# A change to a kernel

A Trainium2 kernel in raw Bass. Each change is traced through the code before it is run; then its result is given, and at the end why.

## The inputs

From the reference program:

~~~python
D_MODEL = 2048
BATCH = 1
SEQ = 256
DEPTH = 2
N_A_LAYERS = DEPTH // 2
N_B_LAYERS = DEPTH - N_A_LAYERS
SSM_WIDTH = D_MODEL // 2
SSM_GROUP = 16
SSM_GROUPS = SSM_WIDTH // SSM_GROUP
SSM_STATE = 64
DT_MIN = 0.001
DT_MAX = 0.1
N_HEADS = 16
HEAD_DIM = 128
N_KV_HEADS = 4
HEADS_PER_KV = N_HEADS // N_KV_HEADS
ATTN_WIDTH = N_HEADS * HEAD_DIM
KV_WIDTH = N_KV_HEADS * HEAD_DIM
N_BRANCH = 3
CMP_BLOCK = 32
CMP_STRIDE = 16
SEL_BLOCK = 64
N_SELECT = 16
WINDOW = 512
Q_BLOCK = 64
B_IN_WIDTH = ATTN_WIDTH * (1 + N_BRANCH) + N_BRANCH * N_HEADS
LN_EPS = 1e-5
DEEPNORM_ALPHA = (2 * DEPTH) ** 0.25
DEEPNORM_BETA = (8 * DEPTH) ** -0.25
MASK_VALUE = -1e30
FORCE_SCORE = 1e6
DEPTH_2 = 1
DIFF_WIDTH = D_MODEL // 2
SB_WIDTH = D_MODEL - DIFF_WIDTH
DIFF_QK_DIM = 64
DIFF_V_DIM = 2 * DIFF_QK_DIM
DIFF_HEADS = DIFF_WIDTH // DIFF_V_DIM
SB_HEAD_DIM = 128
SB_HEADS = SB_WIDTH // SB_HEAD_DIM
D_FF = 4 * D_MODEL
ROPE_THETA = 500000.0
ROPE_FRACTION_DEN = 4
BLOCK_Q = 128
def setup_inputs(seed=0):
    out = dict(first_inputs(seed))
    for name, value in second_inputs(seed + 1).items():
        if name != "x":
            out[name + "_2"] = value
    return out
def setup_inputs(seed=0):
    import zlib
    import numpy as np
    out = dict(_drawn_inputs(seed))
    spreads = {}
    factors = {'a_lam_re': 64.0,
     'a_b_re': 3.596,
     'a_b_im': 3.661,
     'a_c_re': 3.674,
     'a_c_im': 3.496,
     'a_b_glu': 38.178,
     'cmp_pos_k': 61.542,
     'cmp_pos_v': 8.0,
     'lambda_q1_2': 8.0,
     'lambda_k1_2': 8.0}
    for name, (base, spread) in spreads.items():
        noise = np.random.default_rng([zlib.crc32(name.encode()), seed]).standard_normal(out[name].shape)
        drawn = base * np.exp(spread * noise) if base else spread * noise
        out[name] = jnp.asarray(drawn.astype(out[name].dtype))
    for name, factor in factors.items():
        out[name] = (out[name] * factor).astype(out[name].dtype)
    return out
~~~

## The kernel

This version passes the check below. Parts that the changes do not touch are left out, as marked.

~~~python
import math
import numpy as np
import concourse.bass as bass
from concourse import mybir
F32 = mybir.dt.float32
F32R = mybir.dt.float32r
ALU = mybir.AluOpType
ACT = mybir.ActivationFunctionType
AX_X = mybir.AxisListType.X
P = 128
TOK = 256
NT = TOK // P
DM = 2048
KT = DM // P
COLS = 512
SLOTS = 8
SPLIT = 4
# ... lines 18 to 21 left out
PH, NB = 4, TOK // 4
QST = NST // 4
HEADS, KVH, HD = 16, 4, 128
NCMP, CSTRIDE, CBLOCK = 15, 16, 32
# ... lines 26 to 40 left out
U_AIN, U_GLU, U_AOUT, U_KV, U_NSA = 0, 4, 5, 7, 14
U_BOUT, U_QKV, U_WOUT, U_MLP = 30, 34, 46, 50
G_AIN, G_GLU, G_AOUT, G_KV, G_NSA = 0, 4, 6, 10, 16
# ... lines 44 to 53 left out
class Steps:
    def __init__(self, eng, sem):
        self.eng, self.sem, self.base, self.n = eng, sem, 0, 0
    def inc(self, ins):
        ins.then_inc(self.sem, 1)
        self.n += 1
        return self.base + self.n
    def wait(self, value=None):
        self.eng.wait_ge(self.sem, self.base + self.n if value is None else value)
    def link(self, ins):
        self.inc(ins)
        self.wait()
_CONST = {}
# ... lines 67 to 73 left out
def constants():
    c = np.zeros((P, CONST_W), np.float32)
    def put(name, value):
        at, width = _CONST[name]
# ... lines 78 to 88 left out
    pos = np.arange(TOK, dtype=np.float32)
# ... lines 90 to 102 left out
    valid = (n * CSTRIDE + CBLOCK - 1 <= t) & (n < NCMP)
# ... lines 104 to 107 left out
def build(nc, ins, out):
    from contextlib import ExitStack
    ctx = ExitStack()
    base = 16640
    top = [base]
    def at(name, shape, dt, offset):
        return nc.alloc_sbuf_tensor_at(name, shape, dt, offset=offset)
    def sem(name):
# ... lines 116 to 123 stand in the diff
    HH = at("h_high", [P, KT, TOK], F32R, base + 112 * K1)
    HL = at("h_low", [P, KT, TOK], F32R, base + 128 * K1)
    placed = {}
    def region(start, limit):
        place = [start]
        def take(name, shape, dt=F32):
            size = int(np.prod(shape[1:])) * 4
            t = at(name, shape, dt, base + place[0])
            placed[name] = base + place[0]
# ... lines 133 to 136 left out
    END = 207 * K1 + 500
    small = region(144 * K1, 157 * K1)
    CST = small("constants", [P, CONST_W])
    PR = small("param_rows", [P, 2, P])
    PT = small("param_cols", [P, 2, P])
    TMP = small("transposed_tmp", [P, 2, 2, TOK])
    def const(name):
        a, w = _CONST[name]
        return CST[:, a:a + w]
    ID = const("ident")
# ... lines 147 to 159 left out
    YT = ssm("y_cols", [P, CB, TOK])
# ... lines 161 to 173 left out
    BBC = at("b_powers_compact", [P, 2, QST, PH, 16], F32, placed["z_cols"] + 4 * K1)
    CXC = at("c_powers_compact", [P, 3, 2, QST, 16], F32, placed["z_cols"])
    BASE = at("rotation_base", [P, 2, NST, 16], F32, placed["transposed_tmp"])
    XF = [at("x_cols0", [P, KT // 2, TOK], F32, placed["u_cols"]), at("x_cols1", [P, KT // 2, TOK], F32, base + 112 * K1)]
    CX = [at(f"c_powers{i}", [P, PH, 2, QST, 2, 16], F32, base + (96 + 8 * i) * K1) for i in range(2)]
    GL = at("g_low", [P, CB, TOK], F32R, base + 96 * K1)
    core = region(112 * K1, 144 * K1)
# ... lines 181 to 184 left out
    BB = core("b_powers", [P, 2, QST, PH, 2, 16])
    CC = core("c_compact", [P, 2, NST, 16])
    kv = region(157 * K1, END)
    KS = kv("k_slc_cols", [P, KVH, TOK])
    KW = kv("k_win_cols", [P, KVH, TOK])
    VS = kv("v_slc_rows", [P, NT, COLS])
    VW = kv("v_win_rows", [P, NT, COLS])
    KC = kv("k_cmp_cols", [P, 16, KVH])
# ... lines 193 to 201 stand in the diff
    OB = nsa("branch_out", [P, 3, NT, COLS])
    ZB = nsa("z_tmp", [P, NT, COLS])
    QT = nsa("q_cols", [P, 4, TOK])
    PB_ = nsa("probs", [P, 2, 384])
    PTB = nsa("probs_cols", [P, 2, 384])
    CP = nsa("cmp_probs", [P, 2, 4, 16])
    GATE = nsa("gates", [P, NT, GATES])
    NM = nsa("neg_max", [P, 2, 8])
    RS = nsa("row_sum", [P, 2, 8])
# ... lines 211 to 213 left out
    GT = at("gate_cols", [P, TOK], F32, placed["probs"])
    GW = at("gate_w", [P, KT, GATES], F32, base + kv_end)
    GWS = [at("gate_w_high", [P, KT, GATES], F32R, base + kv_end + 3 * K1),
           at("gate_w_low", [P, KT, GATES], F32R, base + kv_end + 6 * K1)]
    HN = at("normed_rows", [P, NT, DM], F32, base + 173 * K1)
    GB2 = at("gain_bias", [P, 2, DM], F32, base + 181 * K1)
    SQR = at("row_squares_out", [P, COLS], F32, base + 203 * K1)
# ... lines 221 to 234 left out
    SM = att("head_small", [P, 2, 24])
# ... lines 236 to 244 left out
    ACC = [ctx.enter_context(nc.psum_tensor(f"acc{i}", [P, NT, COLS], F32)) for i in range(2)]
    BANKS = [ctx.enter_context(nc.psum_tensor(f"banks{i}", [P, 2, COLS], F32)) for i in range(2)]
    BK = [BANKS[i // 2][:, i % 2, :] for i in range(4)]
# ... lines 248 to 251 left out
    slot_used = sem("slot_used")
    acc_free = sem("acc_free")
    act_part = sem("act_part")
# ... lines 255 to 270 left out
    tab_dve, tab_act = sem("tab_dve"), sem("tab_act")
    zeroed = sem("zeroed")
    glu_bias = sem("glu_bias")
    ring_full, ring_read = sem("ring_full"), sem("ring_read")
    bb_ready, cx_first, cx_ready = sem("bb_ready"), sem("cx_first"), sem("cx_ready")
    bb_spread, cx_spread = sem("bb_spread"), sem("cx_spread")
    diag_ready, decay_ready = sem("diag_ready"), sem("decay_ready")
# ... lines 278 to 283 stand in the diff
    s_full, nm_ready, p_ready = sem("s_full"), sem("nm_ready"), sem("p_ready")
    t_full, pt_ready, o_full, o_read = sem("t_full"), sem("pt_ready"), sem("o_full"), sem("o_read")
    z_tanh, z_used = sem("z_tanh"), sem("z_used")
    rot_raw, rot_full = sem("rot_raw"), sem("rot_full")
    a_full, b_full, c_full = sem("a_full"), sem("b_full"), sem("c_full")
    a_dve, a_act, w_dve = sem("a_dve"), sem("a_act"), sem("w_dve")
    b_act, ss_act, ms_dve, r_pool, on_dve = sem("b_act"), sem("ss_act"), sem("ms_dve"), sem("r_pool"), sem("on_dve")
# ... lines 291 to 324 left out
    def _(sp):
        def slot(unit, s, src, view=None):
            if isinstance(unit, int) and unit == U_AIN + 1:
                sp.wait_ge(slot_used, s + 1)
# ... lines 329 to 331 left out
            sp.dma_start(dst, src).then_inc(raw_in[s], 16)
        def unit_wide(unit, w, col0, row0=0):
# ... lines 334 to 353 left out
        def u_phases(q):
            sp.wait_ge(acc_free, q // 2 + 1)
# ... lines 356 to 374 left out
        sp.wait_ge(slot_used, SLOTS * (U_GLU + 1))
        sp.dma_start(X[:, :, :], x_in).then_inc(x_loaded, 16)
        unit_half(U_AOUT + 1, A_OUT, 2 * COLS)
        for u, c in enumerate(KV_COL):
# ... lines 379 to 381 left out
            for s in range(SLOTS):
                w1 = ins["cmp_w1_k" if s < 4 else "cmp_w1_v"]
                src = w1[bass.ds(1024 * (s % 4), 1024), :].rearrange("(i d) e -> d i e", d=HD)
# ... lines 385 to 394 left out
        for n in range(12):
            half, kind = divmod(n, 6)
# ... lines 397 to 410 left out
    def _(pe):
        def tick(tau, s, mode, pair, kt, start, stop, xh, xl):
            k = s % SPLIT
            pe.wait_ge(lo_ready, tau + 1)
            for j in range(2):
                first, last = start and j == 0, stop and j == 1
                for n, (xa, wa) in enumerate(((xh, WH), (xh, WL), (xl, WH))):
# ... lines 418 to 421 left out
                    else:
                        for m in range(4):
                            ins_ = nc.tensor.matmul(ACC[pair][:, m // 2, (m % 2) * TOK:(m % 2 + 1) * TOK],
                                                    wa[:, k, j, m * P:(m + 1) * P], xa[:, kt + j, :],
                                                    start=first and n == 0 and m % 2 == 0, stop=last and n == 2,
                                                    skip_group_check=True)
            ins_.then_inc(slot_used, 1)
        def gemm(unit, group, mode, xh=XH, xl=XL, ready=None, extras=None, s0=0, s1=SLOTS, kt0=0, parity=None):
            g2 = group if parity is None else parity
            if group >= 2:
                pe.wait_ge(acc_free, group - 1)
            for s in range(s0, s1):
                if ready is not None:
                    ready(s)
                tick(unit * SLOTS + s, s, mode, g2 % 2, kt0 + 2 * (s - s0), s == s0, s == s1 - 1, xh, xl)
                if extras is not None:
                    extras(s)
        def tiles_apart(unit, pair, kt0, start, xh, xl):
            for t in range(NT):
                for s in range(SPLIT, SLOTS):
# ... lines 442 to 449 left out
                    if t:
                        ins_.then_inc(slot_used, 1)
                if t == 0:
                    ins_.then_inc(tile_full, 1)
        def tile_turn(first, n, rows=0):
# ... lines 455 to 457 left out
            pe.wait_ge(tile_rows, rows + 4 * t + b + 1)
# ... lines 459 to 461 left out
        def keep_busy(group, n):
            pe.wait_ge(acc_free, group - 1)
# ... lines 464 to 471 left out
        def transposes(first, rows, ready=None, i0=0, i1=8):
# ... lines 473 to 487 left out
        def whole_tick(s):
            pe.wait_ge(raw_in[s], 16)
            pe.wait_ge(tr_tmp, TR_X + s + 1)
            for j in range(2):
                kt = 2 * s + j
                for m in range(4):
                    ins_ = nc.tensor.matmul(ACC[0][:, m // 2, (m % 2) * TOK:(m % 2 + 1) * TOK], RAW[:, s, j, m * P:(m + 1) * P],
                                            XF[kt // 8][:, kt % 8, :], start=kt == 0 and m % 2 == 0, stop=kt == KT - 1,
                                            skip_group_check=True)
            ins_.then_inc(slot_used, 1)
        pe.wait_ge(const_in, 16)
        x_turn(0)
        def params_turn(n):
# ... lines 501 to 504 left out
            nc.tensor.transpose(ACC[1][:, n, 0:P], PR[:, 1 - n, :], ID).then_inc(params_full, 1)
# ... lines 506 to 509 left out
        def c_turn(n):
# ... lines 511 to 515 left out
            for ri in range(2):
                for cb in range(4):
                    for w in range(2):
                        pick = ID.rearrange("p (s w c) -> p s w c", w=2, c=16)[:, :, w, :]
# ... lines 520 to 522 left out
        def b_turn(q):
            pe.wait_ge(bb_spread, q + 1)
            for n in range(4):
                bank = ring(b_fill(q, n))
                for j in range(4):
                    rows = BB[:, j % 2, 2 * n + j // 2, :, :, :].rearrange("p k w c -> p (k w c)")
                    ins_ = nc.tensor.transpose(bank[:, j * P:(j + 1) * P], rows, ID)
                ins_.then_inc(ring_full, 1)
        def u_turn():
            bank = ring(u_fill())
            pe.wait_ge(acc_free, 1)
# ... lines 534 to 640 left out
        for n, (c, k) in enumerate(GLU_ORDER):
            if k == 0:
                pe.wait_ge(acc_free, G_GLU + c - 1)
# ... lines 644 to 647 left out
        for c in range(3):
            gemm(U_AOUT + c // 2, G_AOUT + c, "rows", HH, HL, s0=4 * (c % 2), s1=4 * (c % 2) + 4, kt0=CB,
                 ready=lambda s, c=c: pe.wait_ge(h_ready, 4 + s + 1) if c == 0 else None)
        pe.wait_ge(acc_free, G_AOUT + 2)
        tiles_apart(U_AOUT + 1, (G_AOUT + 3) % 2, CB, True, HH, HL)
        for n in range(6):
            if n == 4:
                keep_busy(G_KV, 7)
            tile_turn(TR_X1, n)
        keep_busy(G_KV, 4)
# ... lines 658 to 660 left out
        gemm(U_KV, G_KV, "cols", ready=tiles_ready(TR_X1), extras=later_turns)
        gemm(U_KV + 1, G_KV + 1, "cols")
        gemm(U_KV + 2, G_KV + 2, "cols")
        pe.wait_ge(comp_dve, 2)
        for kv_ in range(2):
            for s4 in range(4):
                s = 4 * kv_ + s4
# ... lines 668 to 683 stand in the diff
            ins_ = nc.tensor.matmul(BK[1][0:NCMP, h * HD:(h + 1) * HD], HC[:, 1, 0:NCMP, h], W2[:, 1, :],
                                    start=True, stop=True)
        ins_.then_inc(comp_full, 1)
# ... lines 687 to 693 stand in the diff
                                        start=kt == 0 and n == 0, stop=kt == KT - 1 and n == 2)
        ins_.then_inc(gate_full, 1)
        gemm(U_NSA, G_NSA, "cols")
        pe.wait_ge(gate_tanh, 1)
        pe.wait_ge(ln_cols_in, 32)
        nc.tensor.transpose(BK[2][:, P:P + 32], PR[0:32, 1, :], ID[0:32, 0:32])
        for t in range(NT):
            ins_ = nc.tensor.transpose(BK[2][:, t * GATES:(t + 1) * GATES], GT[0:GATES, t * P:(t + 1) * P], ID[0:GATES, 0:GATES])
        ins_.then_inc(gate_full, 1)
        def rows_turn(g):
            pe.wait_ge(rows_ready, g + 1)
            for i in range(2):
                for j in range(2):
                    for t in range(NT):
                        h = 2 * i + j
                        ins_ = nc.tensor.transpose(BK[i][:, (j * NT + t) * P:(j * NT + t + 1) * P],
                                                   YB[:, t, h * P:(h + 1) * P], ID)
                ins_.then_inc(tr_full, 1)
        def group(g, more):
            def scores(n):
                if n == 0:
                    pe.wait_ge(acc_free, g * 4 + (G_NSA + 1))
# ... lines 716 to 774 left out
        for u in range(3):
            gemm(U_BOUT + u, G_BOUT + u, "rows", HH, HL,
                 ready=(lambda s: pe.wait_ge(split_done, TR_Y + s + 1)) if u == 0 else None,
                 extras=(lambda s: rows_turn(3) if s == 2 else None) if u == 0 else None)
        pe.wait_ge(acc_free, G_BOUT + 2)
# ... lines 780 to 790 left out
                ins_ = nc.tensor.matmul(BK[3][:, t_ * P:(t_ + 1) * P], const("ones"), RD[:, t_, :], start=True, stop=True)
# ... lines 792 to 800 left out
        def diff_scores(n):
            h = n % 4
            if h == 0:
                pe.wait_ge(acc_free, G_QKV + 6 * (n // 4) + 3)
# ... lines 805 to 844 left out
        def sb_scores(n):
            h = n % 4
            if h == 0:
                pe.wait_ge(acc_free, G_QKV + 6 * (n // 4) + 6)
# ... lines 849 to 853 left out
        def sb_sums(n):
# ... lines 855 to 859 left out
            nc.tensor.matmul(BK[1][:, P:TOK], const("ones"), c[:, TOK:384], start=False, stop=True,
                             skip_group_check=True).then_inc(sb_summed, 1)
# ... lines 862 to 898 left out
        def residual_turns(chunk):
            pe.wait_ge(acc_free, G_WOUT + chunk + 1)
# ... lines 901 to 922 left out
        def wide(unit, free, pairs, ready=None, extras=None):
# ... lines 924 to 941 left out
        def quarter(q, first, last):
            g0 = q * 8 + G_MLP
            for j in range(4):
                wide(q * 8 + (U_MLP + j), (g0 - 1, g0) if j == 0 else (g0 + (j - 1), g0 + (j - 1)), (0, 1) if j % 2 == 0 else (2, 3),
                     ready=split_ready(TR_H2) if first and j == 0 else None,
                     extras=(lambda s: residual_turns(3) if s == 0 else None) if first and j == 0 else None)
# ... lines 948 to 960 left out
    def _(act):
# ... lines 962 to 972 left out
        def unit(base_=0, first=None, extras=None, ticks=SLOTS):
            for s in range(ticks):
                high(base_)
                if s == 0 and first is not None:
                    first()
                if extras is not None:
                    extras(s)
        def done(ticks, base_=0):
            act.wait_ge(slot_used, base_ + ticks)
# ... lines 982 to 986 left out
        rows = [(PR[0:32, 1, :], ins["a_lam_re"][0].rearrange("(s w) p -> s (w p)", w=2)),
# ... lines 988 to 990 left out
        for dst, src in rows:
# ... lines 992 to 1045 left out
        def b_copy(q):
            for n in range(4):
# ... lines 1048 to 1050 left out
                nc.scalar.activation(BT[:, 2 * n:2 * n + 2, :, :].rearrange("p s r n -> p (s r n)"), bank[:, :], ACT.Copy).then_inc(ring_read, 1)
        def u_turned():
            bank = filled(u_fill())
            nc.scalar.activation(UP[0][:, :, :].rearrange("p s n -> p (s n)"), bank[:, :], ACT.Copy).then_inc(ring_read, 1)
        def bu_copy(q):
            if q:
                act.wait_ge(inputs_read, q)
            for ri in range(2):
                bank = filled(bu_fill(q, ri))
                nc.scalar.activation(BU[:, ri, :, :].rearrange("p s n -> p (s n)"), bank[:, :], ACT.Copy).then_inc(ring_read, 1)
# ... lines 1061 to 1077 left out
        def decay(q):
            if q >= 2:
                act.wait_ge(scanned, q - 1)
            nc.scalar.activation(DECAY[:, q % 2, :, 1:NB], SP[:, 6, 8 * q:8 * q + 8].unsqueeze(2).to_broadcast([P, QST, NB - 1]),
                                 ACT.Copy).then_inc(decay_ready, 1)
        def u_copy(au):
# ... lines 1084 to 1089 left out
            ins_.then_inc(acc_free, 1)
        def z_epilogue(zu):
            for b in range(2):
                if b == 0:
                    done(SLOTS * (zu + 3))
                nc.scalar.activation(ZT[:, 4 * zu + 2 * b:4 * zu + 2 * b + 2, :].rearrange("p m t -> p (m t)"),
                                     ACC[zu][:, b, :], ACT.Tanh, scale=0.5).then_inc(act_part, 1)
        def gelu(q):
            act.wait_ge(y_full, q + 1)
            nc.scalar.activation(YT[:, 2 * q:2 * q + 2, :].rearrange("p m t -> p (m t)"), BK[3][:, :], ACT.Gelu_apprx_tanh).then_inc(gelu_done, 1)
        def beside(tau):
            if tau == 0:
                params_copy(1, 1)
                act.wait_ge(params_done, 1)
                nc.scalar.activation(SP[:, 0, :], PT[:, 1, 64:96], ACT.Exp).then_inc(tab_act, 1)
# ... lines 1105 to 1199 left out
        for c in range(2):
# ... lines 1201 to 1203 left out
            for m in range(4):
                bias = PT[:, 0, 72 + 4 * c + m:73 + 4 * c + m]
                if c == 0 and m == 0:
                    act.wait_ge(glu_bias, 1)
                nc.scalar.activation(ACC[c][:, m // 2, (m % 2) * TOK:(m % 2 + 1) * TOK], ACC[c][:, m // 2, (m % 2) * TOK:(m % 2 + 1) * TOK],
                                     ACT.Tanh, scale=0.5, bias=bias).then_inc(act_part, 1)
# ... lines 1210 to 1212 left out
        def tile_turned(first, m, row, gain, bias):
# ... lines 1214 to 1217 left out
            for kt in range(k0, k0 + width):
                j = kt - k0
                ins_ = nc.scalar.activation(TMP[:, m % 2, :, :].rearrange("p j t -> p (j t)")[:, j * P:(j + 1) * P],
                                            BK[k0 // 4][:, kt % 4 * P:(kt % 4 + 1) * P], ACT.Identity,
                                            scale=PT[:, row, gain + kt:gain + kt + 1], bias=PT[:, row, bias + kt:bias + kt + 1])
            ins_.then_inc(tr_tmp, 1)
        for m in range(9):
            tile_turned(TR_X1, m, 0, 0, 16)
            if m in (4, 6, 7):
                high(0)
        def half_copy(unit_, group, dst, scale=1.0):
            done(SLOTS * (unit_ + 1))
            nc.scalar.activation(dst, ACC[group % 2][:, 0, :], ACT.Copy, scale=scale).then_inc(act_part, 1)
# ... lines 1231 to 1249 stand in the diff
        act.wait_ge(gate_full, 1)
        nc.scalar.activation(GT[0:GATES, :], BK[3][0:GATES, 0:TOK], ACT.Tanh, scale=0.5).then_inc(gate_tanh, 1)
        def rows_copy(g):
            for i in range(2):
                m = g * 2 + (TR_Y + i)
                act.wait_ge(tr_full, m + 1)
                act.wait_ge(split_done, m - 1)
                nc.scalar.activation(TMP[:, i, :, :], BK[i].rearrange("p (j t) -> p j t", j=2)[:, :, :], ACT.Copy).then_inc(tr_tmp, 1)
        def group(g, more, base_):
            def probs(n):
# ... lines 1260 to 1265 left out
                for t in range(NT):
                    lo, w = (0, P) if t == 0 else (P, TOK)
                    ins_ = nc.scalar.activation(PB_[:, n % 2, lo:lo + w], BK[n % 2][:, lo:lo + w], ACT.Exp,
                                                bias=NM[:, n % 2, t:t + 1], accum_out=RS[:, n % 2, t:t + 1])
                ins_.then_inc(p_ready, 1)
            def turned_probs(n):
# ... lines 1272 to 1274 left out
                if n < 2:
                    nc.scalar.activation(PTC[0:16, n, :], BK[2][0:16, :], ACT.Copy).then_inc(pt_ready, 1)
                else:
                    nc.scalar.activation(PTB[:, n % 2, :], BK[2][:, 0:384], ACT.Copy).then_inc(pt_ready, 1)
            def z_tanh_(j):
                act.wait_ge(slot_used, g * 32 + SLOTS * (U_NSA + 2 + j))
                if j:
                    act.wait_ge(z_used, g * 3 + j)
                for t in range(NT):
                    nc.scalar.activation(ZB[:, t, :], ACC[(1 + j) % 2][:, t, :], ACT.Tanh, scale=0.5).then_inc(z_tanh, 1)
# ... lines 1285 to 1298 left out
        def q_epilogue(g):
            act.wait_ge(slot_used, g * 32 + SLOTS * (U_NSA + 5))
            nc.scalar.activation(flat(QT[:, 0:2, :]), ACC[0][:, 0, :], ACT.Copy, scale=HD ** -0.5).then_inc(act_part, 1)
        done(SLOTS * (U_NSA + 1))
        nc.scalar.activation(flat(QT[:, 0:2, :]), ACC[0][:, 0, :], ACT.Copy, scale=HD ** -0.5).then_inc(act_part, 1)
# ... lines 1304 to 1359 left out
        def second_stage(kind, j, i):
            for h in range(4):
                n = 4 * j + h
                order = 8 * j + (0 if kind == "diff" else 4) + h
                if kind == "diff":
                    if i == 4 * h:
                        for m in range(2):
# ... lines 1367 to 1370 left out
                            for t in range(NT):
                                lo, w = (0, P) if t == 0 else (P, TOK)
                                ins_ = nc.scalar.activation(dst[:, n % 2, lo:lo + w], BK[m][:, lo:lo + w], ACT.Exp,
                                                            bias=SM[:, n % 2, 2 * m + t:2 * m + t + 1],
                                                            accum_out=SM[:, n % 2, 4 + 2 * m + t:5 + 2 * m + t])
                            ins_.then_inc(a_act, 1)
                    if i == 4 * h + 2:
# ... lines 1378 to 1380 left out
                        nc.scalar.activation(PT2[:, n % 2, :], BK[2][:, 0:384], ACT.Copy).then_inc(b_act, 1)
# ... lines 1382 to 1385 left out
                else:
                    if i == 4 * h:
# ... lines 1388 to 1391 left out
                        nc.scalar.activation(a, a, ACT.Ln, bias=1.0).then_inc(sb_act, 1)
# ... lines 1393 to 1432 left out
        for ticks, chunks in ((7, (0, 1)), (8, (2,)), (4, ())):
# ... lines 1434 to 1436 left out
            for c in chunks:
                act.wait_ge(acc_free, G_WOUT + c + 1)
# ... lines 1439 to 1441 left out
        def hidden(q, j):
            act.wait_ge(slot_used, q * 64 + SLOTS * (U_MLP + j + 1))
            for b in range(2):
                if j:
                    act.wait_ge(hid_dve, q * 8 + (2 * j - 1 + b))
                nc.scalar.activation(SUM[:, b, :].rearrange("p (m t) -> p m t", m=2), halves(j, b)[:, :, 1, :], ACT.Copy).then_inc(hid_part, 1)
            for b in range(2):
                act.wait_ge(hid_dve, q * 8 + (2 * j + b + 1))
                kt = 4 * j + 2 * b
                nc.scalar.activation(flat(HH[:, kt:kt + 2, :]), HID[:, b, :], ACT.Copy).then_inc(hid_high, 1)
        def quarter(q, base_, last, extras=None):
            for j in range(8):
                ticks = SLOTS - LEAD if last and j == 7 else SLOTS
                unit(base_, first=(lambda j=j: hidden(q, j - 1)) if 1 <= j <= 4 else None, ticks=ticks,
                     extras=extras if j == 0 else None)
                if last and j >= 5:
                    act.wait_ge(acc_free, G_MLP + 24 + j)
# ... lines 1459 to 1478 left out
    def _(v):
        steps = Steps(v, dve_steps)
        seen = [SLOTS]
        V = nc.vector
# ... lines 1483 to 1490 left out
        def unit(base_=0, first=None, extras=None, ticks=SLOTS):
            for s in range(ticks):
                low(base_)
                if s == 0 and first is not None:
                    first()
                if extras is not None:
                    extras(s)
        def flat(x):
            return x.rearrange("p m t -> p (m t)")
        def f32(x):
            return x.bitcast(F32)
        parts = [0]
        def part():
            parts[0] += 1
            v.wait_ge(act_part, parts[0])
        def split(high, low_, src, sem_=None):
# ... lines 1507 to 1515 left out
        def split_turned(first, i0=0, i1=8):
# ... lines 1517 to 1659 left out
        def turn_states(q, i):
            if i == 0:
                steps.wait()
# ... lines 1663 to 1668 left out
            if i == 2:
                steps.wait()
# ... lines 1671 to 1682 left out
        def z_epilogue(zu):
            for b in range(2):
# ... lines 1685 to 1687 left out
                if b:
                    ins_.then_inc(acc_free, 1)
# ... lines 1690 to 1696 left out
        def beside(tau):
# ... lines 1698 to 1749 left out
            if tau == 13:
                v.wait_ge(params_done, 2)
                V.tensor_scalar(PT[:, 0, 72:80], PT[:, 0, 72:80], 0.5, None, ALU.mult, ALU.bypass).then_inc(glu_bias, 1)
# ... lines 1753 to 1770 left out
        steps.wait()
        for c in range(2):
            for b in range(2):
# ... lines 1774 to 1777 left out
                if b:
                    ins_.then_inc(acc_free, 1)
                    v.wait_ge(acc_free, G_GLU + c + 1)
# ... lines 1781 to 1787 left out
                src = YT[:, 4 * c + 2 * b:4 * c + 2 * b + 2, :].rearrange("p k (i n) -> p k i n", i=PH)
                hi_, lo_ = (x[:, kt:kt + 2, :].rearrange("p k (n i) -> p k i n", i=PH) for x in (HH, HL))
                split(hi_, lo_, src, h_ready)
        def residual(unit_done, pair, chunk, alpha=None):
            v.wait_ge(slot_used, unit_done)
            for t in range(NT):
# ... lines 1794 to 1800 left out
                if t:
                    ins_.then_inc(acc_free, 1)
                else:
                    steps.inc(ins_)
        def chunk_stats(chunk, group):
            v.wait_ge(acc_free, group + 1)
            for t in range(NT):
                steps.inc(V.bn_stats(STATS[:, t, chunk, :], X[:, t, chunk * COLS:(chunk + 1) * COLS]))
        def tile_residual(t, chunk, group, alpha):
            xr = X[:, t, chunk * COLS:(chunk + 1) * COLS]
            ins_ = V.scalar_tensor_tensor(xr, xr, alpha, ACC[group % 2][:, t, :], ALU.mult, ALU.add)
            if t:
                ins_.then_inc(acc_free, 1)
                v.wait_ge(acc_free, group + 1)
# ... lines 1815 to 1818 left out
            V.tensor_scalar(MS[:, t:t + 1], MV[:, t, 1:2], LN_EPS, None, ALU.add, ALU.bypass).then_inc(ms_rows, 1)
        def tile_normed(t, c):
            xr = X[:, t, c * COLS:(c + 1) * COLS]
            V.tensor_scalar(xr, xr, MV[:, t, 0:1], RSTD[:, t:t + 1], ALU.subtract, ALU.mult).then_inc(tile_rows, 1)
# ... lines 1823 to 1833 left out
        def layer_norm(order, group, unit_, first):
# ... lines 1835 to 1840 left out
            v.wait_ge(slot_used, SLOTS * unit_)
# ... lines 1842 to 1854 left out
            for m in range(5, 8):
                tile_split(first, m)
                low(0)
            tile_split(first, 8)
        layer_norm(0, G_AOUT + 3, U_KV, TR_X1)
        def half_copy(unit_, group, dst, scale=1.0):
            part()
# ... lines 1862 to 1898 stand in the diff
        steps.wait()
        v.wait_ge(comp_full, 1)
        steps.inc(V.tensor_copy(KC[:, 0:NCMP, :].rearrange("p n h -> p (n h)"), BK[0][:, 0:NCMP * KVH]))
        V.tensor_copy(VC[0:NCMP, :, :].rearrange("p h d -> p (h d)"), BK[1][0:NCMP, :]).then_inc(comp_dve, 1)
        unit(first=lambda: half_copy(U_KV + 5, G_KV + 4, flat(KW[:, 2:4, :])))
        v.wait_ge(natural_done, 1)
        v.wait_ge(gw_in, 16)
        steps.link(V.tensor_copy(GWS[0][:, :, :], GW[:, :, :]))
        V.tensor_tensor(GWS[1][:, :, :], GW[:, :, :], f32(GWS[0][:, :, :]), ALU.subtract).then_inc(gate_split, 1)
        unit(first=lambda: half_copy(U_KV + 6, G_KV + 5, VW[:, 1, :]))
        steps.inc(V.memset(PTC[:, :, :], 0.0))
        v.wait_ge(gate_full, 2)
        for i in range(2):
            ins_ = V.tensor_tensor(PT[:, 1, 16 * i:16 * i + 16], BK[2][:, P + 16 * i:P + 16 * i + 16], PT[:, 0, 32:48], ALU.mult)
# ... lines 1913 to 1920 left out
        steps.wait()
# ... lines 1922 to 1926 left out
        def group(g, more, base_):
            def maxima(n):
                v.wait_ge(s_full, g * 10 + (n + 1))
                if n < 2:
                    c = CP[:, n, :, :]
                    bias = const("cmp_bias")[:, 16 * n:16 * n + 16].unsqueeze(1).to_broadcast([P, 4, 16])
                    steps.link(V.tensor_tensor(c, BK[n][:, 0:64].rearrange("p (h n) -> p h n", h=4), bias, ALU.add))
                    steps.link(V.tensor_reduce(NM[:, n, 0:4], c, AX_X, ALU.max))
                    V.tensor_tensor(c, c, NM[:, n, 0:4].unsqueeze(2).to_broadcast([P, 4, 16]), ALU.subtract).then_inc(nm_ready, 1)
# ... lines 1936 to 1955 left out
            def outputs(n):
                steps.wait()
# ... lines 1958 to 1966 left out
            def z_epilogue(j):
                v.wait_ge(o_read, g * 10 + (2, 6, 10)[j])
                for t in range(NT):
# ... lines 1970 to 1972 left out
                    if t:
                        ins_.then_inc(acc_free, 1)
                        v.wait_ge(acc_free, g * 4 + (G_NSA + 2 + j))
# ... lines 1976 to 2003 left out
        def q_epilogue(g, share):
            v.wait_ge(act_part, share)
            v.wait_ge(slot_used, g * 32 + SLOTS * (U_NSA + 5))
            V.tensor_scalar(flat(QT[:, 2:4, :]), ACC[0][:, 1, :], HD ** -0.5, None, ALU.mult, ALU.bypass).then_inc(acc_free, 1)
# ... lines 2008 to 2050 left out
        def rotary_tables():
# ... lines 2052 to 2055 left out
            steps.wait()
# ... lines 2057 to 2066 left out
        def rotary(n):
            group = [G_QKV, G_QKV + 1, G_QKV + 6, G_QKV + 7][n]
            dst = (DQ, KR)[n % 2]
            for b in range(2):
# ... lines 2071 to 2077 left out
                if n % 2:
                    for m in range(2):
                        half = slice(64 * m, 64 * m + 64)
# ... lines 2081 to 2085 left out
                if b:
                    ins_.then_inc(acc_free, 1)
                else:
                    steps.link(ins_)
        def qkv_epilogue(n):
# ... lines 2091 to 2096 left out
            v.wait_ge(slot_used, SLOTS * (U_QKV + n + 1))
            if j and kind == 3:
                v.wait_ge(c_full, 8)
            for b in range(2):
# ... lines 2101 to 2104 left out
                if b:
                    ins_.then_inc(acc_free, 1)
# ... lines 2107 to 2126 left out
        def second_stage(kind, j, i):
            for h in range(4):
# ... lines 2129 to 2160 left out
                else:
                    if j and i == 4 * h + 8:
                        mean_square(order)
                    if i == 4 * h:
# ... lines 2165 to 2168 left out
                        V.scalar_tensor_tensor(a, b, 2.0, s_, ALU.mult, ALU.subtract).then_inc(sb_abs, 1)
# ... lines 2170 to 2245 left out
        def hidden(q, j):
            for b in range(2):
# ... lines 2248 to 2251 left out
                if b:
                    ins_.then_inc(acc_free, 1)
                else:
                    steps.inc(ins_)
            for b in range(2):
                if b:
                    v.wait_ge(acc_free, q * 8 + (G_MLP + j + 1))
                else:
                    steps.wait()
# ... lines 2261 to 2264 left out
            for b in range(2):
                kt = 4 * j + 2 * b
                v.wait_ge(hid_high, q * 8 + (2 * j + b + 1))
                V.tensor_tensor(flat(HL[:, kt:kt + 2, :]), HID[:, b, :], f32(flat(HH[:, kt:kt + 2, :])), ALU.subtract).then_inc(h_ready, 1)
        def quarter(q, base_, last, extras=None):
# ... lines 2270 to 2298 left out
        def last_tile(t):
            xr = X[:, t, 3 * COLS:]
            if t:
                v.wait_ge(slot_used, SLOTS * (U_MLP + 32))
# ... lines 2303 to 2317 left out
    def _(pool):
        GP = nc.gpsimd
        steps = Steps(pool, pool_steps)
# ... lines 2321 to 2323 left out
        rows = [(PR[0:16, 0, :], tiles(ins["ln_g"][0])), (PR[16:32, 0, :], tiles(ins["ln_b"][0])),
# ... lines 2325 to 2328 left out
        for dst, src in rows:
            pool.dma_start(dst, src).then_inc(params_in, 16)
# ... lines 2331 to 2341 left out
        def gains(dst, name, layer, cols):
            src = ins[name][layer] if layer is not None else ins[name]
# ... lines 2344 to 2348 left out
        for half in range(2):
# ... lines 2350 to 2354 left out
            if half == 0:
# ... lines 2356 to 2358 left out
            pool.wait_ge(gain_in, 32 * (half + 1))
            if half == 0:
                steps.n = 1
            for n in range(4):
                t, part_ = n % 2, slice(n // 2 * COLS, (n // 2 + 1) * COLS)
                xr = X[:, t, half * DM // 2 + n // 2 * COLS:half * DM // 2 + (n // 2 + 1) * COLS]
                pool.wait_ge(slot_used, U_KV * SLOTS + 3 + 16 * half + 4 * n)
                steps.link(GP.tensor_tensor(xr, xr, GB[:, 0, part_], ALU.mult))
                pool.wait_ge(slot_used, U_KV * SLOTS + 5 + 16 * half + 4 * n)
                ins_ = GP.tensor_tensor(xr, xr, GB[:, 1, part_], ALU.add)
                if half and n == 3:
                    ins_.then_inc(natural_done, 1)
                else:
# ... lines 2372 to 2378 stand in the diff
        for i, name in enumerate(("ln_g", "ln_b")):
            pool.dma_start(GB2[:, i, :], ins[name][1].partition_broadcast(P)).then_inc(gain_in, 16)
        for m in range(2):
            GP.memset(DK[64 - 64 * m:128 - 64 * m, m, :, :], 0.0).then_inc(zeroed, 1)
            pool.wait_ge(zeroed, 6 + m)
        for i, name in enumerate(("lambda_q1_2", "lambda_k1_2", "lambda_q2_2", "lambda_k2_2")):
            pool.dma_start(LAM4[:, i, :], ins[name][0].partition_broadcast(P)).then_inc(lam_in, 16)
# ... lines 2386 to 2392 left out
        def second_stage(kind, j, i):
            for h in range(4):
# ... lines 2395 to 2399 left out
                else:
                    if j and i == 4 * h + 8:
                        head_rsqrt(order)
                    if i == 4 * h + 5:
                        pool.wait_ge(sb_act, 3 * n + 3)
                        d = SA[:, n % 2, :].rearrange("p (b q) -> p b q", b=3)[:, 0:3:2, :]
                        GP.tensor_tensor(d, d, const("strict").unsqueeze(1).to_broadcast([P, 2, P]), ALU.mult).then_inc(f_pool, 1)
# ... lines 2407 to 2436 left out
~~~

## The check

Each version is built for the chip and then run in the instruction-level simulator with its race detector on. The run must end, and the outputs must be finite and agree with the reference within bounds. A version can fail by a data race, a semaphore race, a deadlock, NaN or inf, wrong values, a read of memory that it has not written, or a refusal by the build. The simulator fills memory that was never written with NaN and refuses most reads of bytes that still belong to an earlier tile.

## Change 1, to the kernel above

~~~diff
--- before.py
+++ after.py
@@ -116,8 +116,8 @@
         return ctx.enter_context(nc.semaphore(name))
     K1 = 1024
     RAW = at("raw", [P, SLOTS, 2, COLS], F32, base)
-    WH = at("w_high", [P, SPLIT, 2, COLS], F32R, base + 32 * K1)
-    WL = at("w_low", [P, SPLIT, 2, COLS], F32R, base + 48 * K1)
+    WHL = at("w_high_low", [P, 2, SPLIT, 2, COLS], F32R, base + 32 * K1)
+    WH, WL = (WHL[:, part, :, :, :] for part in range(2))
     XX = at("x_high_low", [P, KT, 2, TOK], F32R, base + 64 * K1)
     XH, XL = (XX[:, :, part, :] for part in range(2))
     X = at("x_rows", [P, NT, DM], F32, base + 96 * K1)
@@ -193,9 +193,10 @@
     VC = kv("v_cmp_rows", [P, KVH, HD])
     kv_end = (157 + 16) * K1 + 256 + 2048
     comp = region(kv_end, END)
-    KVC = comp("kv_cmp", [P, 2, TOK, 2, KVH + 1], F32R)
+    KVS = comp("kv_sums", [P, 10, COLS])
+    KVC = at("kv_cmp", [P, 2, 2, CSTRIDE, TOK // CSTRIDE, 2, KVH], F32R, base + 112 * K1)
     GB = comp("gain_bias_half", [P, 2, DM // 2])
-    HS = comp("cmp_sums", [P, 2, NCMP, KVH + 1])
+    HS = comp("cmp_rows", [P, 2, P])
     HC = comp("cmp_hidden", [P, 2, 16, KVH])
     W2 = comp("cmp_w2", [P, 2, HD])
     nsa = region(kv_end, END)
@@ -278,6 +279,7 @@
     inputs_read, scanned = sem("inputs_read"), sem("scanned")
     u_in = [sem(f"u_in{i}") for i in range(1, PH)]
     hs_ready, taps_done, y_full = sem("hs_ready"), sem("taps_done"), sem("y_full")
+    kv_added, kv_high, comp_turned = sem("kv_added"), sem("kv_high"), sem("comp_turned")
     comp_full, comp_act, comp_dve = sem("comp_full"), sem("comp_act"), sem("comp_dve")
     gate_split, gate_full, gate_tanh = sem("gate_split"), sem("gate_full"), sem("gate_tanh")
     gw_in = sem("gw_in")
@@ -668,16 +670,26 @@
                 pe.wait_ge(lo_ready, (U_KV + 3) * SLOTS + s + 1)
                 for i8 in range(8):
                     i = 8 * s4 + i8
-                    first, last = i == 0, i == 31
-                    for n, wa in enumerate((WH, WL)):
-                        w = wa[:, s % SPLIT, :, :].rearrange("p k (i e) -> p (k i) e", e=HD)[:, i8, :]
-                        r = KVC[:, kv_, i:i + CSTRIDE * (NCMP - 1) + 1:CSTRIDE, :, :].rearrange("p n s h -> p n (s h)")
-                        o = BK[kv_][:, 0:NCMP * 2 * (KVH + 1)].rearrange("p (n r) -> p n r", n=NCMP)
-                        ins_ = nc.tensor.matmul(o, w, r, start=first and n == 0, stop=last and n == 1)
+                    half, i16 = divmod(i, CSTRIDE)
+                    rows = KVC[:, kv_, half, i16, half:half + NCMP, :, :].rearrange("p n s h -> p (n s h)")
+                    ins_ = nc.tensor.matmul(BK[kv_][0:8 * NCMP, 0:2 * P], rows, WHL[:, :, s % SPLIT, i8 // 4, i8 % 4 * P:(i8 % 4 + 1) * P],
+                                            start=i == 0, stop=i == 31)
                 ins_.then_inc(slot_used, 1)
-        gemm(U_KV + 4, G_KV + 3, "rows")
+        def comp_turn(s):
+            if s != 1:
+                return
+            pe.wait_ge(comp_act, 2)
+            pick = ID[0:8 * NCMP, 0:8 * NCMP].rearrange("p (n s h) -> p n s h", s=2, h=KVH)
+            for kv_ in range(2):
+                for w in range(2):
+                    for part_ in range(2):
+                        ins_ = nc.tensor.matmul(BK[2][:, 64 * kv_:64 * kv_ + NCMP * KVH].rearrange("p (n h) -> p n h", h=KVH),
+                                                KVS[0:8 * NCMP, 8 + kv_, w * P:(w + 1) * P], pick[:, :, part_, :],
+                                                start=kv_ + w + part_ == 0, stop=w + part_ == 2, skip_group_check=True)
+            ins_.then_inc(comp_turned, 1)
+        gemm(U_KV + 4, G_KV + 3, "rows", extras=comp_turn)
         pe.wait_ge(kvp_in, 32)
-        pe.wait_ge(comp_act, 2)
+        pe.wait_ge(comp_act, 4)
         nc.tensor.matmul(BK[0][:, 0:NCMP * KVH], W2[:, 0, :], HC[:, 0, 0:NCMP, :].rearrange("p n h -> p (n h)"),
                          start=True, stop=True)
         for h in range(KVH):
@@ -687,7 +699,7 @@
         gemm(U_KV + 5, G_KV + 4, "cols")
         gemm(U_KV + 6, G_KV + 5, "rows")
         pe.wait_ge(gate_split, 1)
-        pe.wait_ge(comp_dve, 4)
+        pe.wait_ge(comp_dve, 3)
         for kt in range(KT):
             for n, (xa, wi) in enumerate(((XH, 0), (XH, 1), (XL, 0))):
                 ins_ = nc.tensor.matmul(BK[3][0:GATES, 0:TOK], GWS[wi][:, kt, :], xa[:, kt, :],
@@ -1231,19 +1243,30 @@
         def flat(x):
             return x.rearrange("p m t -> p (m t)")
         def kvc_high(n):
-            done(SLOTS * (U_KV + n + 1))
-            for b in range(2):
-                nc.scalar.activation(KVC[:, n, :, 0, 2 * b:2 * b + 2].rearrange("p t h -> p h t"),
-                                     ACC[(G_KV + n) % 2][:, b, :].rearrange("p (h t) -> p h t", h=2), ACT.Copy).then_inc(act_part, 1)
+            for k in range(4):
+                b, half = divmod(k, 2)
+                if k < 3:
+                    act.wait_ge(kv_added, 3 * n + k + 1)
+                else:
+                    act.wait_ge(acc_free, G_KV + n + 1)
+                nc.scalar.activation(KVC[:, n, half, :, :, 0, 2 * b:2 * b + 2].rearrange("p i n h -> p h n i"),
+                                     KVS[:, 4 * n + k, :].rearrange("p (h n i) -> p h n i", h=2, i=CSTRIDE), ACT.Copy).then_inc(kv_high, 1)
         unit(ticks=SLOTS - 3)
         unit(first=lambda: kvc_high(0))
         unit(first=lambda: kvc_high(1))
         unit(first=lambda: half_copy(U_KV + 2, G_KV + 2, flat(KS[:, 0:2, :])))
-        unit()
-        act.wait_ge(comp_dve, 3)
-        for i in range(2):
-            nc.scalar.activation(HC[:, i, 0:NCMP, :], HS[:, i, :, 0:KVH], ACT.Gelu_apprx_tanh,
-                                 bias=HS[:, i, 0, KVH:KVH + 1]).then_inc(comp_act, 1)
+        def comp_rows():
+            done(SLOTS * (U_KV + 4))
+            for kv_ in range(2):
+                nc.scalar.activation(KVS[0:8 * NCMP, 8 + kv_, 0:2 * P], BK[kv_][0:8 * NCMP, 0:2 * P], ACT.Copy).then_inc(comp_act, 1)
+        def comp_hidden(s):
+            if s != 2:
+                return
+            act.wait_ge(comp_turned, 1)
+            for i in range(2):
+                nc.scalar.activation(HC[:, i, 0:NCMP, :].rearrange("p n h -> p (n h)"), BK[2][:, 64 * i:64 * i + NCMP * KVH],
+                                     ACT.Gelu_apprx_tanh).then_inc(comp_act, 1)
+        unit(first=comp_rows, extras=comp_hidden)
         unit(first=lambda: half_copy(U_KV + 4, G_KV + 3, VS[:, 0, :]))
         unit(first=lambda: half_copy(U_KV + 5, G_KV + 4, flat(KW[:, 0:2, :])))
         unit(first=lambda: half_copy(U_KV + 6, G_KV + 5, VW[:, 0, :]))
@@ -1862,37 +1885,36 @@
             v.wait_ge(slot_used, SLOTS * (unit_ + 1))
             ins_ = V.tensor_scalar(dst, ACC[group % 2][:, 1, :], scale, None, ALU.mult, ALU.bypass)
             ins_.then_inc(acc_free, 1)
-        def kvc_low(n):
-            for b in range(2):
-                part()
-                hi_, lo_ = (KVC[:, n, :, part_, 2 * b:2 * b + 2].rearrange("p t h -> p h t") for part_ in range(2))
-                ins_ = V.tensor_tensor(lo_, ACC[(G_KV + n) % 2][:, b, :].rearrange("p (h t) -> p h t", h=2), f32(hi_), ALU.subtract)
-                if b:
-                    ins_.then_inc(acc_free, 1)
-                else:
-                    steps.inc(ins_)
+        def kv_pieces(x):
+            return x.rearrange("p (h n i) -> p h n i", h=2, i=CSTRIDE)
+        def kvc_add(n):
+            pos = (PT[:, 0, 80:112], PT[:, 1, 96:128])[n]
+            v.wait_ge(slot_used, SLOTS * (U_KV + n + 1))
+            for k in range(4):
+                b, half = divmod(k, 2)
+                shift = pos[:, CSTRIDE * half:CSTRIDE * (half + 1)].unsqueeze(1).unsqueeze(1).to_broadcast([P, 2, TOK // CSTRIDE, CSTRIDE])
+                V.tensor_tensor(kv_pieces(KVS[:, 4 * n + k, :]), kv_pieces(ACC[(G_KV + n) % 2][:, b, :]), shift,
+                                ALU.add).then_inc(kv_added if k < 3 else acc_free, 1)
+        def kvc_low(n, k):
+            b, half = divmod(k, 2)
+            v.wait_ge(kv_high, 4 * n + k + 1)
+            if k < 3:
+                v.wait_ge(kv_added, 3 * n + k + 1)
+            else:
+                v.wait_ge(acc_free, G_KV + n + 1)
+            hi_, lo_ = (KVC[:, n, half, :, :, part_, 2 * b:2 * b + 2].rearrange("p i n h -> p h n i") for part_ in range(2))
+            ins_ = V.tensor_tensor(lo_, kv_pieces(KVS[:, 4 * n + k, :]), f32(hi_), ALU.subtract)
+            if k == 3:
+                ins_.then_inc(comp_dve, 1)
+            else:
+                steps.inc(ins_)
+        def kvc_lows(n):
+            return lambda s: kvc_low(n, s - 1) if 1 <= s <= 4 else None
         unit(ticks=SLOTS - 3)
-        unit(first=lambda: kvc_low(0))
-        def positions():
-            kvc_low(1)
-            v.wait_ge(acc_free, G_KV + 2)
-            for i, src in enumerate((PT[:, 0, 80:112], PT[:, 1, 96:128])):
-                for part_ in range(2):
-                    steps.inc(V.tensor_scalar(KVC[:, i, :, part_, KVH].rearrange("p (b t) -> p b t", b=2),
-                                              const("ones").unsqueeze(1).to_broadcast([P, 2, P]), 0.0, None, ALU.mult, ALU.bypass))
-                steps.wait()
-                hi_, lo_ = (KVC[:, i, 0:CBLOCK, part_, KVH] for part_ in range(2))
-                steps.link(V.tensor_copy(hi_, src))
-                V.tensor_tensor(lo_, src, f32(hi_), ALU.subtract).then_inc(comp_dve, 1)
-        unit(first=positions)
+        unit(first=lambda: kvc_add(0), extras=kvc_lows(0))
+        unit(first=lambda: kvc_add(1), extras=kvc_lows(1))
         unit(first=lambda: half_copy(U_KV + 2, G_KV + 2, flat(KS[:, 2:4, :])))
         unit()
-        v.wait_ge(slot_used, SLOTS * (U_KV + 4))
-        for i in range(2):
-            sums = BK[i][:, 0:NCMP * 2 * (KVH + 1)].rearrange("p (n s h) -> p n s h", n=NCMP, s=2)
-            steps.link(V.tensor_copy(HS[:, i, :, :], sums[:, :, 1, :]))
-            ins_ = V.tensor_tensor(HS[:, i, :, :], HS[:, i, :, :], sums[:, :, 0, :], ALU.add)
-            (steps.inc if i == 0 else (lambda x: x.then_inc(comp_dve, 1)))(ins_)
         unit(first=lambda: half_copy(U_KV + 4, G_KV + 3, VS[:, 1, :]))
         steps.inc(V.memset(KC[:, NCMP:16, :], 0.0))
         steps.inc(V.memset(VC[:, :, :], 0.0))
@@ -2372,7 +2394,7 @@
                     steps.inc(ins_)
         for i, name in enumerate(("ln_g", "ln_b")):
             pool.dma_start(PR[16 * i:16 * i + 16, 1, :], tiles(ins[name][1])).then_inc(ln_cols_in, 16)
-        pool.wait_ge(comp_dve, 4)
+        pool.wait_ge(comp_dve, 3)
         pool.dma_start(GW[:, :, :], B_IN[:, ZW * 4:ZW * 4 + GATES].rearrange("(k p) n -> p k n", p=P)).then_inc(gw_in, 16)
         pool.wait_ge(tr_full, TR_Y + 8)
         pool.wait_ge(o_read, 40)
~~~

### Trace

1. The hunks, in order.
   - WH and WL become views of one tensor WHL at 32K.
   - KVC moves to base+112K in a new shape. KVS [P,10,COLS] takes its old place, and HS changes shape.
   - Semaphores kv_added, kv_high and comp_turned are new.
   - PE: the compression matmuls swap operands and write `BK[kv_][0:120, 0:256]`. comp_turn writes BK[2]. Its waits become comp_act 4 and comp_dve 3.
   - ACT: kvc_high reads KVS; comp_rows and comp_hidden are new.
   - DVE: kvc_add and kvc_low(n, k) replace kvc_low and positions. The HS sums and their slot_used wait go.
   - Pool: the comp_dve wait becomes 3.

2. WHL: one part is 4·2·512·4 = 16384 bytes, so part 0 sits at 32K and part 1 at 48K, the old addresses. XH and XL already use views built this way.

3. Does comp still fit? kv_end = 179456 and END = 212468, which leaves 33012 bytes. KVS 20480 + GB 8192 + HS 1024 + HC 512 + W2 1024 = 31232. It fits with 1780 to spare. KVS covers exactly the bytes of the old KVC, so GB stays; HC and W2 move up 416 bytes. What lived earlier in the last 416 bytes, and when W2 is loaded, is in lines left out.

4. KVC at 112K: 2·2·16·16·2·4·4 = 32768 bytes, ending at 144K, where `small` begins. It covers HH and HL exactly. Are those still being read? Their last printed readers are the U_AOUT matmuls, which precede U_KV on PE. The first KVC write follows kv_added 1, which follows `v.wait_ge(slot_used, SLOTS * (U_KV + n + 1))`. By the skill's TensorE page, matmuls complete in program order, so those reads are over. The next HH writes come from the TR_Y turns, after PE transposes that follow the compression. No overlap remains.

5. kvc_add(0): pos[:, 0:16] for half 0 and pos[:, 16:32] for half 1, broadcast to [P,2,16,16], is added to ACC[0][:, b, :] viewed as (h n i), giving KVS 0..3. There is one PSUM input, which is legal. Are the PT columns written? DVE waited params_done 2 at tau 13, long before. The k = 0,1,2 adds raise kv_added to 1..3, and k = 3 raises acc_free to 11. For n = 1, kv_added reaches 4..6 and acc_free 12. The waits `3 * n + k + 1` and `G_KV + n + 1` match. gemm group 12 waits acc_free 11, after ACC[0]'s only reader; ACT no longer reads it.

6. kvc_high(0) waits kv_added 1, 2, 3, then acc_free 11, and raises kv_high to 1..4; n = 1 gives 5..8. kvc_low(0,0) runs at s = 1 and waits kv_high 1 and kv_added 1, so the same-engine read after write is closed explicitly. The last, (1,3) at s = 4, waits kv_high 8 and acc_free 12. Can they lock? DVE issues all four adds before any kvc_low, and the adds wait only on slot_used, so no cycle forms.

7. The lows k = 0..2 raise only dve_steps, while PE waits `comp_dve, 2`. Are they complete by then? The skill calls the VectorE queue strict FIFO. What remains is whether the last low's increment vouches for the earlier ones, also to the race detector. chunk_stats reads X[:, 0] behind only the t = 1 acc_free increment, so the detector accepts that form. ACT's high parts are covered because every kvc_low waits its kv_high.

8. The removed part() calls are two per n on DVE, against two act_part increments per n on ACT: both sides drop four. half_copy remains one to one. Any absolute `share` value passed to q_epilogue is in lines left out.

9. Compression values. i = 0: half 0, i16 0, blocks 0..14 with pos[0]. i = 17: half 1, i16 1, blocks 1..15 with pos[17]. i = 31: half 1, i16 15, blocks 1..15. Token 16n+i meets pos[i], as it should. The stationary operand is 15·2·4 = 120 contiguous columns. The moving operand is [P,2,128], taken at k = i8//4, column (i8%4)·128, which equals the old (k i) e index. The output is 120 partitions by 256 fp32, 1 KiB, inside one bank. The output is flat while the moving operand has two free dims; the counts agree at 256, and the Trainium skill does not say whether the builder wants equal ranks.

10. comp_rows runs after `done(SLOTS * (U_KV + 4))`. ACT units, running ahead by LEAD ticks, cover U_KV, +1, +2, +3, then +4 with comp_rows, so it waits for unit +3 only, having issued ticks 0 to 3 of +4. It copies 120 partitions from BK[0] and BK[1] into KVS 8 and 9 (comp_act 2). PE, after tick s = 1, waits comp_act 2. ACT has issued the splits for PE's ticks s = 0 to 3 before comp_rows, so PE's tick s = 1 can run. No ring closes.

11. comp_turn: lhsT is [120,128] and rhs is pick [120,15,4], which selects rows (n, part, h). Summing w = 0,1 and part = 0,1 gives all four high/low products. Only kv_ = w = part_ = 0 has start. By the skill's PSUM rule that clears the bits of the whole bank, so kv_ = 1's first matmul at columns 64..123 overwrites and later ones add. The groups are sequential on disjoint columns, so nothing is lost. BK[2]'s earlier reader, ACT's tile_turned, precedes comp_rows on ACT and is closed by comp_act 2.

12. comp_hidden reads columns 0..59 and 64..123, all written on 128 partitions, after comp_turned 1, and raises comp_act to 4. The position bias is already in the sums, so dropping `bias=` is consistent. PE writes BK[0] and BK[1] again only after comp_act 4, past ACT's reads. HC is written before that point too.

13. comp_dve now counts lows(0) = 1, lows(1) = 2, VC copy = 3. The Pool wait 3 guards the GW load over KVS 0 and 1; GWS covers up to KVS 4. All reads of those rows are over, as the VC copy follows comp_full. The removed DVE slot_used wait guarded only BK reads that are gone. QT lies over KVS 8 and 9, but is written after comp_turned and comp_full.

14. HS has no reader left, so its never-written bytes do no harm.

15. No fault is found. The riskiest new access is KVC over HH and HL, closed by the slot_used wait in kvc_add; next is the BK[2] accumulation, closed by the single start. What remains open is the rank of the matmul operands and the shifted W2 bytes. The forecast is a pass.

Verdict before the run: it passes the check (chance of passing: 82 in 100).

### Result

The version passed the check. It also gave the right result on a Trainium2 chip.

## Why change 1 passed

A near version read memory that it had not written, or went out of bounds:

~~~text
RuntimeError: Attempt to read data for sbuf tensor w_both_52 (id: 9) accessed memory that's potentially conflicting with
  - w_high_50 (line 114, 
~~~

From that version to this one (the hunks that bear on the fault; 2 others are left out):

~~~diff
--- before.py
+++ after.py
@@ -117,7 +117,6 @@
     K1 = 1024
     RAW = at("raw", [P, SLOTS, 2, COLS], F32, base)
-    WH = at("w_high", [P, SPLIT, 2, COLS], F32R, base + 32 * K1)
-    WL = at("w_low", [P, SPLIT, 2, COLS], F32R, base + 48 * K1)
-    WHL = at("w_both", [P, 2, SPLIT, 2, COLS], F32R, base + 32 * K1)
+    WHL = at("w_high_low", [P, 2, SPLIT, 2, COLS], F32R, base + 32 * K1)
+    WH, WL = (WHL[:, part, :, :, :] for part in range(2))
     XX = at("x_high_low", [P, KT, 2, TOK], F32R, base + 64 * K1)
     XH, XL = (XX[:, :, part, :] for part in range(2))
@@ -1257,14 +1256,16 @@
         unit(first=lambda: kvc_high(1))
         unit(first=lambda: half_copy(U_KV + 2, G_KV + 2, flat(KS[:, 0:2, :])))
-        unit()
-        done(SLOTS * (U_KV + 4))
-        for kv_ in range(2):
-            for w in range(2):
-                nc.scalar.activation(KVS[0:8 * NCMP, 8 + kv_, w * P:(w + 1) * P], BK[kv_][0:8 * NCMP, w * P:(w + 1) * P],
-                                     ACT.Copy).then_inc(comp_act, 1)
-        act.wait_ge(comp_turned, 1)
-        for i in range(2):
-            nc.scalar.activation(HC[:, i, 0:NCMP, :].rearrange("p n h -> p (n h)"), BK[2][:, 64 * i:64 * i + NCMP * KVH],
-                                 ACT.Gelu_apprx_tanh).then_inc(comp_act, 1)
+        def comp_rows():
+            done(SLOTS * (U_KV + 4))
+            for kv_ in range(2):
+                nc.scalar.activation(KVS[0:8 * NCMP, 8 + kv_, 0:2 * P], BK[kv_][0:8 * NCMP, 0:2 * P], ACT.Copy).then_inc(comp_act, 1)
+        def comp_hidden(s):
+            if s != 2:
+                return
+            act.wait_ge(comp_turned, 1)
+            for i in range(2):
+                nc.scalar.activation(HC[:, i, 0:NCMP, :].rearrange("p n h -> p (n h)"), BK[2][:, 64 * i:64 * i + NCMP * KVH],
+                                     ACT.Gelu_apprx_tanh).then_inc(comp_act, 1)
+        unit(first=comp_rows, extras=comp_hidden)
         unit(first=lambda: half_copy(U_KV + 4, G_KV + 3, VS[:, 0, :]))
         unit(first=lambda: half_copy(U_KV + 5, G_KV + 4, flat(KW[:, 0:2, :])))
~~~

The easiest place to break was the weight buffer. The compression matmul now takes high and low weights in one operand, `WHL[:, :, s % SPLIT, i8 // 4, i8 % 4 * P:(i8 % 4 + 1) * P]`, which needs one tensor over both halves. This version allocates only `w_high_low` at `base + 32 * K1` and derives the old names from it: `WH, WL = (WHL[:, part, :, :, :] for part in range(2))`. Writers through WH and WL and the reader through WHL therefore name the same tensor. Each part is 16384 bytes, so the addresses are unchanged.

The near version kept `w_high` and `w_low` and laid `w_both` over the same bytes. Its message refuses a read of `w_both_52` because the memory is "potentially conflicting with" `w_high_50`; the printed list breaks off there. The rule comes from the message and the stated check: most reads through one allocation of bytes that still belong to another are refused.

The printed near diff also merges the four ACT copies out of BK[0] and BK[1] into two and spreads the ACT work over a unit's ticks; two other hunks are not printed. The message does not concern those lines. In this version the counts close: two `comp_rows` increments meet `pe.wait_ge(comp_act, 2)`, and two more meet `pe.wait_ge(comp_act, 4)`. The chip run was also right.

The trace in hindsight. The forecast was right. Step 2 decided it: WHL is the one tensor and WH and WL are its views at the old addresses. It gave addresses and an analogy with XH and XL, but did not state the name rule that the near version broke. Recounted: comp 31232 of 33012 bytes, KVC 32768 bytes, kv_added to 6, kv_high to 8, comp_act to 4, comp_dve to 3; all hold. Step 7's open doubt, whether the last low's increment vouches for the earlier ones, is settled for the race detector by the pass, as is step 9's on operand ranks for the build. Step 3 left the W2 load, and step 8 the value of `share`, to lines left out. Step 7 rested on what the detector accepts elsewhere.

To carry over. When a change reads two existing buffers through one wider operand, check that the wide tensor is the only allocation and that the old names are views of it, so that the bytes are written and read under one tensor.
